# A change to a kernel

A Trainium2 kernel in Tile. Each change is traced through the code before it is run; then its result is given, and at the end why.

## The inputs

From the reference program:

~~~python
D_MODEL = 1024
BATCH = 1
SEQ = 1024
DEPTH = 1
DSA_PATTERNS = ((128, 1), (512, 4), (2048, 16))
DSA_GROUPS = 3
DSA_HEADS = 8
DSA_HEAD_DIM = 64
DSA_WIDTH = DSA_HEADS * DSA_HEAD_DIM
DSA_BLOCK = 128
ROPE_THETA = 10000.0
GDN_HEADS = 8
GDN_KEY_DIM = 64
GDN_VAL_DIM = 64
GDN_K_WIDTH = GDN_HEADS * GDN_KEY_DIM
GDN_V_WIDTH = GDN_HEADS * GDN_VAL_DIM
GDN_CONV = 4
GDN_CHUNK = 64
NORM_EPS = 1e-6
IN_SIZES = (
    DSA_GROUPS * 3 * DSA_WIDTH,
    DSA_WIDTH,
    2 * GDN_K_WIDTH + GDN_V_WIDTH,
    GDN_V_WIDTH,
    GDN_HEADS,
    GDN_HEADS,
    D_MODEL,
    D_MODEL,
)
IN_WIDTH = sum(IN_SIZES)
kernel_name = 'hybrid_dilated_attn_gated_deltanet_block'
_drawn_inputs = setup_inputs
def setup_inputs(seed: int = 0) -> dict:
    key = jax.random.key(seed)
    ks = jax.random.split(key, 12)
    f32 = jnp.float32
    x = jax.random.normal(ks[0], (BATCH, SEQ, D_MODEL), f32)
    norm_w = 1.0 + 0.05 * jax.random.normal(ks[1], (DEPTH, D_MODEL), f32)
    w_in = jax.random.normal(ks[2], (DEPTH, D_MODEL, IN_WIDTH), f32) * D_MODEL ** -0.5
    conv_w = jax.random.normal(ks[3], (DEPTH, GDN_CONV, 2 * GDN_K_WIDTH + GDN_V_WIDTH), f32) * GDN_CONV ** -0.5
    a_log = jnp.log(jax.random.uniform(ks[4], (DEPTH, GDN_HEADS), f32, 1.0, 16.0))
    dt_bias = 0.5 * jax.random.normal(ks[5], (DEPTH, GDN_HEADS), f32)
    gdn_norm_w = 1.0 + 0.05 * jax.random.normal(ks[6], (DEPTH, GDN_VAL_DIM), f32)
    w_up_a = jax.random.normal(ks[7], (DEPTH, DSA_WIDTH, D_MODEL), f32) * DSA_WIDTH ** -0.5
    w_up_b = jax.random.normal(ks[8], (DEPTH, GDN_V_WIDTH, D_MODEL), f32) * GDN_V_WIDTH ** -0.5
    w_out = jax.random.normal(ks[9], (DEPTH, D_MODEL, D_MODEL), f32) * D_MODEL ** -0.5
    final_norm_w = 1.0 + 0.05 * jax.random.normal(ks[10], (D_MODEL,), f32)
    return {'x': x, 'norm_w': norm_w, 'w_in': w_in, 'conv_w': conv_w, 'a_log': a_log,
            'dt_bias': dt_bias, 'gdn_norm_w': gdn_norm_w, 'w_up_a': w_up_a, 'w_up_b': w_up_b,
            'w_out': w_out, 'final_norm_w': final_norm_w}
def setup_inputs(seed=0):
    import zlib
    import numpy as np
    out = dict(_drawn_inputs(seed))
    spreads = {}
    factors = {'gdn_norm_w': 3.654}
    for name, (base, spread) in spreads.items():
        noise = np.random.default_rng([zlib.crc32(name.encode()), seed]).standard_normal(out[name].shape)
        drawn = base * np.exp(spread * noise) if base else spread * noise
        out[name] = jnp.asarray(drawn.astype(out[name].dtype))
    for name, factor in factors.items():
        out[name] = (out[name] * factor).astype(out[name].dtype)
    return out
~~~

## The kernel

This version passes the check below. Parts that the changes do not touch are left out, as marked.

~~~python
from contextlib import ExitStack
import numpy as np
import concourse.bass as bass
import concourse.tile as tile
from concourse import mybir
from concourse._compat import with_exitstack
F32 = mybir.dt.float32
F16 = mybir.dt.float16
BF16 = mybir.dt.bfloat16
AF = mybir.ActivationFunctionType
ALU = mybir.AluOpType
AX = mybir.AxisListType
PSUM = bass.MemoryType.PSUM
S = 1024
D = 1024
KT = 8
EPS = 1e-6
H_SCALE = 16.0
W_SCALE = 256.0
P_SCALE = 1.0 / (H_SCALE * W_SCALE)
NEG = -1.0e30
U_ATT = 0
U_GDN = 18
U_Z = 24
U_GATE = 28
N_UNITS = 36
def att_unit(g, hs, what):
    return U_ATT + (g * 2 + hs) * 3 + what
def gdn_unit(hb, what):
    return U_GDN + hb * 3 + what
@with_exitstack
def hybrid_block(ctx: ExitStack, tc: tile.TileContext, A, dbg=None):
    nc = tc.nc
    V, SC, PE, GP = nc.vector, nc.scalar, nc.tensor, nc.gpsimd
    def dump(name, ap):
        if dbg and name in dbg:
            nc.sync.dma_start(out=dbg[name], in_=ap)
    def STT(out, in0, scalar, in1, op0, op1, eng=None):
        (eng or V).scalar_tensor_tensor(out, in0, scalar, in1, op0=op0, op1=op1)
    def TT(out, in0, in1, op, eng=None):
        (eng or V).tensor_tensor(out, in0, in1, op)
    base = ctx.enter_context(tc.tile_pool(name="base", bufs=1))
    ps = ctx.enter_context(tc.tile_pool(name="ps", bufs=1, space=PSUM))
    def bank(tag, bufs):
        return ps.tile([128, 512], F32, name=f"ps_{tag}", tag=tag, bufs=bufs)
    start = [ctx.enter_context(ExitStack()) for _ in range(2)]
    wst = ctx.enter_context(tc.tile_pool(name="wst", bufs=1))
    sp = start[0].enter_context(tc.tile_pool(name="start", bufs=1))
    spr = start[1].enter_context(tc.tile_pool(name="startr", bufs=1, side="right"))
    xs = [(sp if i < 2 else spr).tile([128, KT, 256], F32, name=f"xs{i}") for i in range(4)]
    def load_x(i):
        for c in range(2):
            nc.sync.dma_start(out=xs[i][:, 4 * c:4 * c + 4], in_=A["xT"][i, :, 4 * c:4 * c + 4])
    load_x(0)
    cons = base.tile([128, A["cons"].shape[1]], F32, name="cons")
    nc.sync.dma_start(out=cons, in_=A["cons"])
    off = [0]
    def part(n):
        off[0] += n
        return cons[:, off[0] - n:off[0]]
    ident = part(128)
    later = part(128)
    upto = part(128)
    ones = part(128)
    half_ind = part(2)
    upto64 = part(64)
    hide64 = part(64)
    normw = part(KT)
    convw = part(48).rearrange("p (c j) -> p c j", j=4)
    alog = part(8)
    dtb = part(8)
    gnw = part(1)
    hide_b = base.tile([128, 64], BF16, name="hide_b")
    ident_b = base.tile([128, 128], BF16, name="ident_b")
    cw = base.tile([128, 12, 4], F32, name="cw")
    V.tensor_copy(hide_b, hide64)
    V.tensor_copy(ident_b, ident)
    V.tensor_scalar(cw, convw, 0.5 * P_SCALE, None, op0=ALU.mult)
    epsc = base.tile([128, 1], F32, name="epsc")
    V.memset(epsc, EPS)
    onec = base.tile([128, 1], F32, name="onec")
    V.memset(onec, 1.0)
    h_hi = base.tile([128, KT, S], F16, name="h_hi", tag="h_hi")
    h_lo = base.tile([128, KT, S], F16, name="h_lo", tag="h_lo")
    nw16 = base.tile([128, KT], F32, name="nw16")
    V.tensor_scalar(nw16, normw, H_SCALE, None, op0=ALU.mult)
    first = base.tile([128, 1], F32, name="first")
    SC.activation(first, epsc, AF.Sqrt)
    def split_w(src, hi, lo):
        n = hi.shape[2]
        for c in range(2):
            with tc.high_priority():
                st = wst.tile([128, 4, n], F32, name="wstage", tag="wstage", bufs=2)
                nc.gpsimd.dma_start(out=st, in_=src[:, 4 * c:4 * c + 4])
                SC.activation(hi[:, 4 * c:4 * c + 4], st, AF.Copy, scale=W_SCALE)
                STT(lo[:, 4 * c:4 * c + 4], st, W_SCALE, hi[:, 4 * c:4 * c + 4], ALU.mult, ALU.subtract)
    def load_unit(src):
        with tc.high_priority():
            hi = wst.tile([128, KT, 256], F16, name="whi", tag="whi", bufs=2)
            lo = wst.tile([128, KT, 256], F16, name="wlo", tag="wlo", bufs=2)
        split_w(src, hi, lo)
        return hi, lo
    last_mm = [None]
    def mm3(out, w, mov, ks=range(KT), first=True, last=True):
        wh, wl = w
        mh, ml = mov
        ks = list(ks)
        for i, k in enumerate(ks):
            PE.matmul(out, lhsT=wh(k), rhs=mh(k), start=first and i == 0, stop=False, skip_group_check=True)
            PE.matmul(out, lhsT=wh(k), rhs=ml(k), start=False, stop=False, skip_group_check=True)
            last_mm[0] = PE.matmul(out, lhsT=wl(k), rhs=mh(k), start=False, stop=last and i == len(ks) - 1,
                                   skip_group_check=True).ins
    def proj_cs(w, ct, hf):
        hi, lo = w
        p = bank("mm", 3)
        cs, ts = slice(ct * 128, ct * 128 + 128), slice(hf * 512, hf * 512 + 512)
        mm3(p, (lambda k: hi[:, k, cs], lambda k: lo[:, k, cs]),
            (lambda k: h_hi[:, k, ts], lambda k: h_lo[:, k, ts]))
        return p
    rr = base.tile([128, 8], F32, name="rr")
    diag = base.tile([128, 2, 128], F32, name="diag")
    def split_h(i):
        pr = bank("G", 2)
        for c in range(4):
            sq = sp.tile([128, 2, 256], F32, name="sq", tag="sq", bufs=2)
            SC.activation(sq, xs[i][:, 2 * c:2 * c + 2], AF.Square)
            for k in range(2):
                for tt in range(2):
                    PE.matmul(pr[:, tt:tt + 1], lhsT=sq[:, k, tt * 128:tt * 128 + 128], rhs=ones[:, 0:1],
                              start=(c == 0 and k == 0 and tt == 0), stop=(c == 3 and k == 1), skip_group_check=True)
        r = rr[:, 2 * i:2 * i + 2]
        SC.activation(r, pr[:, 0:2], AF.Sqrt, bias=epsc, scale=1.0 / D)
        V.reciprocal(r, r)
        TT(diag, ident[:, None, :].to_broadcast([128, 2, 128]), r[:, :, None].to_broadcast([128, 2, 128]), ALU.mult)
        pb = bank("G", 2)
        PE.matmul(pb[:, :256], lhsT=ones, rhs=diag.rearrange("p a b -> p (a b)"), start=True, stop=True)
        sl = slice(i * 256, i * 256 + 256)
        for k0 in range(0, KT, 4):
            x = xs[i][:, k0:k0 + 4]
            TT(x, x, pb[:, None, :256].to_broadcast([128, 4, 256]), ALU.mult)
            for k in range(k0, k0 + 4):
                SC.activation(h_hi[:, k, sl], xs[i][:, k], AF.Copy, scale=nw16[:, k:k + 1])
                STT(h_lo[:, k, sl], xs[i][:, k], nw16[:, k:k + 1], h_hi[:, k, sl], ALU.mult, ALU.subtract)
    w_first = [load_unit(A["w"][att_unit(2, 0, 0)])]
    load_x(1)
    split_h(0)
    w_first.append(load_unit(A["w"][att_unit(2, 0, 1)]))
    load_x(2)
    load_x(3)
    for i in range(1, 4):
        split_h(i)
    for e in start:
        e.close()
    dram = {}
    for g in (1, 2):
        for hs in range(2):
            dram[g, hs] = tc.dram_tile([S, 264], F32, name=f"og{g}{hs}")
    o4 = ctx.enter_context(tc.tile_pool(name="o4", bufs=1))
    oT = {}
    def new_oT(br, ct, pool):
        oT[br, ct] = pool.tile([128, S], F32, name=f"oT{br}{ct}", tag=f"oT{br}", bufs=5)
    kp_ = ctx.enter_context(ExitStack())
    kp = kp_.enter_context(tc.tile_pool(name="keys", bufs=1, side="right"))
    kT = [kp.tile([128, 16, 64], F32, name=f"kT{c}") for c in range(4)]
    att = ctx.enter_context(ExitStack())
    ap = att.enter_context(tc.tile_pool(name="att", bufs=1, side="right"))
    ropex = ctx.enter_context(ExitStack())
    rp = ropex.enter_context(tc.tile_pool(name="rope", bufs=1))
    tabs = rp.tile([128, 2, S], F32, name="tabs")
    nc.sync.dma_start(out=tabs, in_=A["tabs"])
    amask = ap.tile([128, 384], F32, name="amask")
    nc.sync.dma_start(out=amask, in_=A["amask"])
    DIL = (1, 4, 8)
    def rope_half(g, pt, hf, ab):
        d = DIL[g]
        ts = slice(hf * 512, hf * 512 + 512)
        with tc.high_priority():
            for ct in range(2):
                x = rp.tile([128, 512], F32, name="rx", tag=f"rx{ct}", bufs=2)
                SC.copy(x, ab[ct])
                ab[ct] = x
            cos, sin = tabs[:, 0, ts], tabs[:, 1, ts]
            for n, (u, v, op) in (("A", (0, 1, ALU.subtract)), ("B", (1, 0, ALU.add))):
                t1 = rp.tile([128, 512], F32, name="rt1", tag="rt1", bufs=1)
                t2 = rp.tile([128, 512], F32, name="rt2", tag="rt2", bufs=1)
                TT(t1, ab[u], cos, ALU.mult)
                TT(t2, ab[v], sin, ALU.mult)
                o = rp.tile([128, 512], F32, name="ro", tag="ro", bufs=2)
                TT(o, t1, t2, op)
                ov = o.rearrange("p (n r) -> p r n", r=d)
                nn = 512 // d
                dst = [pt[n + x].rearrange("p (r n) -> p r n", r=d)[:, :, hf * nn:hf * nn + nn]
                       for x in "hl"]
                SC.copy(dst[0], ov)
                TT(dst[1], ov, dst[0], ALU.subtract)
    def rope_out(pt, pieces):
        with tc.high_priority():
            for name, dst in pieces:
                for hd in range(4):
                    for o in dst(hd):
                        nc.sync.dma_start(out=o, in_=pt[name][32 * hd:32 * hd + 32])
    def rope_tiles():
        return {n: rp.tile([128, S], F16, name=f"pc{n}", tag=f"pc{n}", bufs=1) for n in ("Ah", "Al", "Bh", "Bl")}
    def rope_unit(g, w, pieces):
        pt = rope_tiles()
        for hf in range(2):
            rope_half(g, pt, hf, [proj_cs(w, ct, hf) for ct in range(2)])
        rope_out(pt, pieces)
    def rope_first(g, ws, pieces):
        pts = [rope_tiles(), {}]
        for n in "AB":
            both = ap.tile([128, 2, S], F16, name=f"pk{n}", tag="Vh" if n == "A" else "Vl", bufs=2)
            pts[1][n + "h"], pts[1][n + "l"] = both[:, 0], both[:, 1]
        for hf in range(2):
            ab = [[bank("mm", 3), bank("mm", 3)], [bank("S", 2), bank("S", 2)]]
            for qt in range(2):
                ts = slice(hf * 512 + qt * 256, hf * 512 + qt * 256 + 256)
                for (hi, lo), banks in zip(ws, ab):
                    for ct in range(2):
                        cs = slice(ct * 128, ct * 128 + 128)
                        mm3(banks[ct][:, qt * 256:qt * 256 + 256], (lambda k: hi[:, k, cs], lambda k: lo[:, k, cs]),
                            (lambda k: h_hi[:, k, ts], lambda k: h_lo[:, k, ts]), first=(qt == 0))
            for pt, banks in zip(pts, ab):
                rope_half(g, pt, hf, banks)
        for pt, pc in zip(pts, pieces):
            rope_out(pt, pc)
    def att_proj(g, hs):
        Q = ap.tile([128, 4, S], F16, name="Qs", tag="Qs", bufs=2)
        K = ap.tile([128, 4, S], F16, name="Ks", tag="Ks", bufs=2)
        Kl = ap.tile([128, 2, S], F16, name="Kl", tag="Kl", bufs=2)
        def qrow(base_even, base_odd):
            return lambda hd: [Q[b:b + 32, hd] for b in [base_even if hd % 2 == 0 else base_odd]]
        q_out = [("Ah", qrow(0, 64)), ("Bh", qrow(32, 96)), ("Al", qrow(64, 0)), ("Bl", qrow(96, 32))]
        k_out = [
            ("Ah", lambda hd: [K[0:32, hd], K[64:96, hd]]),
            ("Bh", lambda hd: [K[32:64, hd], K[96:128, hd]]),
            ("Al", lambda hd: [Kl[64 * (hd % 2):64 * (hd % 2) + 32, hd // 2]]),
            ("Bl", lambda hd: [Kl[64 * (hd % 2) + 32:64 * (hd % 2) + 64, hd // 2]]),
        ]
        if g == 2 and hs == 0:
            rope_first(g, w_first, [q_out, k_out])
        else:
            rope_unit(g, load_unit(A["w"][att_unit(g, hs, 0)]), q_out)
            rope_unit(g, load_unit(A["w"][att_unit(g, hs, 1)]), k_out)
        wh, wl = load_unit(A["w"][att_unit(g, hs, 2)])
        Vh = ap.tile([128, 8, 256], F16, name="Vh", tag="Vh", bufs=2)
        Vl = ap.tile([128, 8, 256], F16, name="Vl", tag="Vl", bufs=2)
        def tok(h, k, j):
            if g == 0:
                return h[:, k, j * 128:j * 128 + 128]
            if g == 1:
                return h[:, k].rearrange("p (n r) -> p r n", r=4)[:, j // 2, 128 * (j % 2):128 * (j % 2) + 128]
            return h[:, k].rearrange("p (n r) -> p r n", r=8)[:, j]
        for jj in range(4):
            p = bank("mm", 3)
            for u in range(2):
                j = 2 * jj + u
                mm3(p[:, u * 256:u * 256 + 256], (lambda k: tok(h_hi, k, j), lambda k: tok(h_lo, k, j)),
                    (lambda k: wh[:, k], lambda k: wl[:, k]), first=(u == 0))
            with tc.high_priority():
                vh = Vh[:, 2 * jj:2 * jj + 2].rearrange("p a b -> p (a b)")
                vl = Vl[:, 2 * jj:2 * jj + 2].rearrange("p a b -> p (a b)")
                SC.activation(vh, p, AF.Copy, scale=H_SCALE * P_SCALE)
                STT(vl, p, H_SCALE * P_SCALE, vh, ALU.mult, ALU.subtract)
        return Q, K, Kl, Vh, Vl
    cexp = 0.125 / (H_SCALE * H_SCALE)
    def att_run(g, hs, ts):
        Q, K, Kl, Vh, Vl = ts
        for j in range(8):
            if g == 0:
                kb = [j - 1, j] if j else [j]
            elif g == 1:
                kb = [j - 1, j] if j % 2 else [j]
            else:
                kb = [j]
            nk = len(kb)
            mask = amask[:, 256 - 128 * nk:256] if g < 2 else amask[:, 256:384]
            osb = ap.tile([128, 264], F32, name="osb", tag="osb", bufs=3)
            po = bank("O", 1)
            for par in range(2):
                psc = bank("S", 2)
                for u in range(2):
                    hd = 2 * u + par
                    out = psc[:, u * 256:u * 256 + 128 * nk]
                    ks = slice(kb[0] * 128, kb[0] * 128 + 128 * nk)
                    qs = slice(j * 128, j * 128 + 128)
                    rows = slice(64 * par, 64 * par + 64)
                    PE.matmul(out, lhsT=Q[:, hd, qs], rhs=K[:, hd, ks], start=(u == 0), stop=False,
                              skip_group_check=True)
                    PE.matmul(out, lhsT=Q[rows, hd, qs], rhs=Kl[rows, u, ks], start=False, stop=True,
                              skip_group_check=True)
                pt = bank("G", 2)
                sm = ap.tile([128, 2, 256], F32, name="sm", tag="sm", bufs=2)
                P = sm
                for u in range(2):
                    hd = 2 * u + par
                    V.tensor_tensor_reduce(sm[:, u, :128 * nk], psc[:, u * 256:u * 256 + 128 * nk], mask,
                                           -cexp, -NEG, ALU.add, ALU.min, accum_out=osb[:, 256 + hd:257 + hd])
                for u in range(2):
                    hd = 2 * u + par
                    SC.activation(P[:, u, :128 * nk], sm[:, u, :128 * nk], AF.Exp, bias=osb[:, 256 + hd:257 + hd],
                                  scale=-1.0, accum_out=osb[:, 260 + hd:261 + hd])
                    for i in range(nk):
                        c = (u * nk + i) * 128
                        PE.transpose(pt[:, c:c + 128], P[:, u, i * 128:i * 128 + 128], ident)
                n = 256 * nk
                th = ap.tile([128, 512], F16, name="th", tag="th", bufs=2)
                tl = ap.tile([128, 512], F16, name="tl", tag="tl", bufs=2)
                SC.copy(th[:, :n], pt[:, :n])
                TT(tl[:, :n], pt[:, :n], th[:, :n], ALU.subtract)
                for u in range(2):
                    hd = 2 * u + par
                    out = po[:, hd * 64:hd * 64 + 64]
                    vs = slice(hd * 64, hd * 64 + 64)
                    for i, b in enumerate(kb):
                        c = slice((u * nk + i) * 128, (u * nk + i) * 128 + 128)
                        PE.matmul(out, lhsT=th[:, c], rhs=Vh[:, b, vs], start=(hd == 0 and i == 0), stop=False,
                                  skip_group_check=True)
                        PE.matmul(out, lhsT=th[:, c], rhs=Vl[:, b, vs], start=False, stop=False,
                                  skip_group_check=True)
                        PE.matmul(out, lhsT=tl[:, c], rhs=Vh[:, b, vs], start=False, stop=(i == nk - 1),
                                  skip_group_check=True)
            SC.copy(osb[:, :256], po[:, :256])
            if g == 1:
                dst = dram[g, hs].rearrange("(n r) c -> r n c", r=4)[j // 2, 128 * (j % 2):128 * (j % 2) + 128]
                nc.sync.dma_start(out=dst, in_=osb)
            elif g == 2:
                nc.sync.dma_start(out=dram[g, hs].rearrange("(n r) c -> r n c", r=8)[j], in_=osb)
            else:
                combine(hs, j, osb)
    def combine(hs, j, osb):
        rows = slice(j * 128, j * 128 + 128)
        og = ap.tile([128, 2, 264], F32, name="og", tag="og", bufs=2)
        for i, g in enumerate((1, 2)):
            nc.sync.dma_start(out=og[:, i], in_=dram[g, hs][rows])
        md = ap.tile([128, 3, 8], F32, name="md", tag="md", bufs=2)
        V.tensor_copy(md[:, 0], osb[:, 256:264])
        V.tensor_copy(md[:, 1:3], og[:, :, 256:264])
        sml = ap.tile([128, 3, 4], F32, name="sml", tag="sml", bufs=2)
        f = ap.tile([128, 3, 4], F32, name="f", tag="f", bufs=2)
        mx = ap.tile([128, 3, 4], F32, name="mx", tag="mx", bufs=2)
        TT(mx[:, 0], md[:, 0, :4], md[:, 1, :4], ALU.min)
        TT(mx[:, 0], mx[:, 0], md[:, 2, :4], ALU.min)
        TT(sml, md[:, :, :4], mx[:, 0:1].to_broadcast([128, 3, 4]), ALU.subtract)
        SC.activation(f, sml, AF.Exp, scale=-1.0)
        TT(sml, f, md[:, :, 4:8], ALU.mult)
        TT(mx[:, 1], sml[:, 0], sml[:, 1], ALU.add)
        TT(mx[:, 1], mx[:, 1], sml[:, 2], ALU.add)
        V.reciprocal(mx[:, 2], mx[:, 1])
        STT(f, f, 1.0 / H_SCALE, mx[:, 2:3].to_broadcast([128, 3, 4]), ALU.mult, ALU.mult)
        def hv(x):
            return x.rearrange("p (h v) -> p h v", v=64)
        for i, src in ((1, og[:, 0, :256]), (2, og[:, 1, :256]), (0, osb[:, :256])):
            TT(hv(src), hv(src), f[:, i, :, None].to_broadcast([128, 4, 64]), ALU.mult)
        acc = ap.tile([128, 256], F32, name="acc", tag="acc", bufs=2)
        TT(acc, og[:, 0, :256], og[:, 1, :256], ALU.add)
        TT(acc, acc, osb[:, :256], ALU.add)
        pt = bank("G", 2)
        for c in range(2):
            PE.transpose(pt[:, c * 128:c * 128 + 128], acc[:, c * 128:c * 128 + 128], ident)
        for c in range(2):
            SC.copy(oT["a", 2 * hs + c][:, rows], pt[:, c * 128:c * 128 + 128])
    for g in (2, 1, 0):
        for hs in range(2):
            ts = att_proj(g, hs)
            if g == 0 and hs == 1:
                ropex.close()
            if g == 0:
                for c in range(2):
                    new_oT("a", 2 * hs + c, o4)
            att_run(g, hs, ts)
    for ct in range(4):
        dump(f"oTa{ct}", oT["a", ct])
    att.close()
    gctx = ctx.enter_context(ExitStack())
    gp = gctx.enter_context(tc.tile_pool(name="gdn", bufs=1, side="right"))
    pctx = ctx.enter_context(ExitStack())
    pp_ = pctx.enter_context(tc.tile_pool(name="gpre", bufs=1))
    p2_ = pctx.enter_context(tc.tile_pool(name="gpre2", bufs=1))
    def bc(x, n):
        return x[..., None].to_broadcast(list(x.shape) + [n])
    wba = pp_.tile([128, KT, 16], F32, name="wba")
    nc.sync.dma_start(out=wba, in_=A["w_ba"])
    wbah = pp_.tile([128, KT, 16], F16, name="wbah")
    wbal = pp_.tile([128, KT, 16], F16, name="wbal")
    SC.activation(wbah, wba, AF.Copy, scale=W_SCALE)
    STT(wbal, wba, W_SCALE, wbah, ALU.mult, ALU.subtract)
    ba = pp_.tile([128, 8, 16], F32, name="ba")
    pba = bank("mm", 3)
    for t in range(8):
        tk = slice(t * 128, t * 128 + 128)
        mm3(pba[:, t * 16:t * 16 + 16], (lambda k: h_hi[:, k, tk], lambda k: h_lo[:, k, tk]),
            (lambda k: wbah[:, k], lambda k: wbal[:, k]), first=(t == 0))
    SC.activation(ba, pba[:, :128].rearrange("p (t c) -> p t c", c=16), AF.Copy, scale=P_SCALE)
    beta = gp.tile([128, 8, 8], F32, name="beta")
    gg = gp.tile([128, 8, 8], F32, name="gg")
    tmpa = pp_.tile([128, 8, 8], F32, name="tmpa")
    SC.activation(beta, ba[:, :, 0:8], AF.Exp, scale=-1.0)
    V.tensor_scalar(beta, beta, 1.0, None, op0=ALU.add)
    V.reciprocal(beta, beta)
    TT(gg, ba[:, :, 8:16], dtb[:, None, :].to_broadcast([128, 8, 8]), ALU.add)
    STT(tmpa, gg, -1.0, gg, ALU.mult, ALU.max)
    SC.activation(tmpa, tmpa, AF.Exp, scale=-1.0)
    SC.activation(tmpa, tmpa, AF.Ln, bias=onec)
    STT(gg, gg, 0.0, tmpa, ALU.max, ALU.add)
    ea = pp_.tile([128, 8], F32, name="ea")
    SC.activation(ea, alog, AF.Exp)
    STT(gg, gg, -1.0, ea[:, None, :].to_broadcast([128, 8, 8]), ALU.mult, ALU.mult)
    eG = gp.tile([128, 8, 8], F32, name="eG")
    eGl = gp.tile([128, 8, 8], F32, name="eGl")
    dec = gp.tile([128, 8, 2, 4], F32, name="dec")
    pg = bank("G", 2)
    ggf = gg.rearrange("p t h -> p (t h)")
    PE.matmul(pg[:, 0:64], lhsT=upto, rhs=ggf, start=True, stop=True, skip_group_check=True)
    PE.matmul(pg[:, 64:128], lhsT=later, rhs=ggf, start=False, stop=True, skip_group_check=True)
    gx = pp_.tile([128, 8, 2, 8], F32, name="gx")
    for c2 in range(2):
        V.tensor_scalar(gx[:, :, c2], gg, half_ind[:, c2:c2 + 1], None, op0=ALU.mult)
    ones64 = pp_.tile([128, 64], F32, name="ones64")
    V.memset(ones64, 1.0)
    for h2 in range(2):
        PE.matmul(pg[64 * h2:64 * h2 + 64, 128:192], lhsT=ones64,
                  rhs=gx.rearrange("p t c (q e) -> p (t c) q e", e=2)[:, :, :, h2],
                  start=False, stop=True, skip_group_check=True)
    SC.activation(eG.rearrange("p t h -> p (t h)"), pg[:, 0:64], AF.Exp)
    SC.activation(eGl.rearrange("p t h -> p (t h)"), pg[:, 64:128], AF.Exp)
# ... lines 427 to 429 left out
    qT = [gp.tile([128, 16, 64], F32, name=f"qT{c}") for c in range(4)]
    E = [gp.tile([128, 8, 2, 2, 64], F32, name=f"E{hb}") for hb in range(2)]
    MT = [gp.tile([128, 8, 2, 2, 64], F32, name=f"MT{hb}") for hb in range(2)]
    Rv = gp.tile([128, 8, 8, 64], F32, name="Rv")
    kss = gp.tile([128, 8, 8], F32, name="kss")
    qss = gp.tile([128, 8, 8], F32, name="qss")
    rk = gp.tile([128, 8, 8], F32, name="rk")
    rq = gp.tile([128, 8, 8], F32, name="rq")
    brk = gp.tile([128, 8, 8], F32, name="brk")
    bgk = gp.tile([128, 8, 8], F32, name="bgk")
    def conv_silu(hb, what, c, w, dst):
        cidx = 4 * what + 2 * hb + c
        xp = None
        for hf in range(2):
            p = proj_cs(w, c, hf)
            with tc.high_priority():
                xc = pp_.tile([128, 515], F32, name="xc", tag="xc", bufs=2)
                if hf == 0:
                    V.memset(xc[:, 0:3], 0.0)
                else:
                    V.tensor_copy(xc[:, 0:3], xp[:, 512:515])
                SC.copy(xc[:, 3:515], p)
                a = pp_.tile([128, 512], F32, name="ca", tag="ca", bufs=2)
                V.tensor_scalar(a, xc[:, 3:515], cw[:, cidx, 3:4], None, op0=ALU.mult)
                for j in (2, 1, 0):
                    STT(a, xc[:, j:j + 512], cw[:, cidx, j:j + 1], a, ALU.mult, ALU.add)
                th = pp_.tile([128, 512], F32, name="cth", tag="cth", bufs=1)
                SC.activation(th, a, AF.Tanh)
                STT(dst[:, 8 * hf:8 * hf + 8].rearrange("p c i -> p (c i)"), th, 1.0, a, ALU.add, ALU.mult)
            xp = xc
    def rnorm(dst, ssum, post):
        tt = p2_.tile([128, 8, 4], F32, name="rn", tag="rn", bufs=2)
        SC.activation(tt, ssum, AF.Sqrt, bias=epsc)
        V.reciprocal(dst, tt)
        if post != 1.0:
            V.tensor_scalar(dst, dst, post, None, op0=ALU.mult)
    def heads_h2(x):
        return x.rearrange("p t (q e) -> p t e q", e=2)
    def decay(hb):
        gh = heads_h2(gg[:, :, 4 * hb:4 * hb + 4])
        for t in range(8):
            gm = p2_.tile([128, 2, 2, 64], F32, name="gm", tag="gm", bufs=1)
            TT(gm, bc(gh[:, t], 64), upto64[:, None, None, :].to_broadcast([128, 2, 2, 64]), ALU.mult)
            p = bank("G", 2)
            PE.matmul(p[:, :256], lhsT=later, rhs=gm.rearrange("p a b c -> p (a b c)"), start=True, stop=False)
            PE.matmul(p[:, :256], lhsT=ident_b, rhs=hide_b[:, None, :].to_broadcast([128, 4, 64]),
                      start=False, stop=True)
            SC.activation(E[hb][:, t].rearrange("p a b c -> p (a b c)"), p[:, :256], AF.Exp)
    def sumsq(hb, src, dst):
        for t in range(8):
            p = bank("G", 2)
            for c in range(2):
                PE.transpose(p[:, c * 128:c * 128 + 128],
                             src[2 * hb + c][:, 2 * t:2 * t + 2].rearrange("p c i -> p (c i)"), ident)
            sq = p2_.tile([128, 4, 64], F32, name="gsq", tag="gsq", bufs=1)
            SC.activation(sq, p[:, :256].rearrange("p (h c) -> p h c", c=64), AF.Square)
            V.tensor_reduce(dst[:, t, 4 * hb:4 * hb + 4], sq, AX.X, ALU.add)
    def pairs(hb, src, dst):
        for t0 in (0, 4):
            for h2 in range(2):
                p = bank("G", 2)
                rows = slice(64 * h2, 64 * h2 + 64)
                for tt in range(4):
                    for c in range(2):
                        for c2 in range(2):
                            ch = 2 * (t0 + tt) + c2
                            o = (tt * 2 + c) * 64
                            PE.matmul(p[64 * c2:64 * c2 + 64, o:o + 64], lhsT=kT[2 * hb + c][rows, ch],
                                      rhs=src[2 * hb + c][rows, ch], start=(tt == 0 and c == 0), stop=True,
                                      skip_group_check=True)
                fl = lambda x: x[:, t0:t0 + 4, h2].rearrange("p t q i -> p t (q i)")
                TT(fl(dst), p.rearrange("p (t m) -> p t m", t=4), fl(E[hb]), ALU.mult)
    def keys_side(hb):
        hsl = slice(4 * hb, 4 * hb + 4)
        sumsq(hb, kT, kss)
        rnorm(rk[:, :, hsl], kss[:, :, hsl], 1.0)
        TT(brk[:, :, hsl], rk[:, :, hsl], beta[:, :, hsl], ALU.mult)
        TT(bgk[:, :, hsl], brk[:, :, hsl], eG[:, :, hsl], ALU.mult)
        pack = p2_.tile([128, 2, 8, 4], F32, name="pack", tag="pack", bufs=1)
        for i, x in enumerate((brk, rk)):
            V.tensor_copy(pack[:, i].rearrange("p t (e q) -> p t e q", e=2), heads_h2(x[:, :, hsl]))
        pp = bank("G", 2)
        PE.transpose(pp[0:64, 0:128], pack.rearrange("p a t h -> p (a t h)"), ident)
        packT = p2_.tile([64, 128], F32, name="packT", tag="packT", bufs=1)
        SC.copy(packT, pp[0:64, 0:128])
        sc_d = tc.dram_tile([2, 4, 32, 32], F32, name=f"sc_d{hb}")
        for i in range(2):
            nc.sync.dma_start(out=sc_d[i].rearrange("k n i -> n k i"),
                              in_=packT[32 * i:32 * i + 32].rearrange("p (k i) -> p k i", i=32))
        bsc = p2_.tile([128, 2, 32], F32, name="bsc", tag="bsc", bufs=2)
        nc.sync.dma_start(out=bsc, in_=sc_d.rearrange("a k n i -> (k n) a i"))
        pairs(hb, kT, MT[hb])
        m_d = tc.dram_tile([4, 32, 32, 32], F32, name=f"m_d{hb}")
        for kb in range(4):
            b = kb % 2
            nc.sync.dma_start(out=m_d[kb].rearrange("n j i -> j n i"),
                              in_=MT[hb][32 * kb:32 * kb + 32].rearrange("p t e q i -> p (t e q) i")[:, :, 32 * b:32 * b + 32])
        return m_d, bsc
    def solve(hb, m_d, bsc):
        As = p2_.tile([128, 32, 32], F32, name="As", tag="As", bufs=1)
# ... lines 530 to 532 left out
        X = p2_.tile([128, 32, 32], F32, name="X", tag="X", bufs=1)
        GP.memset(X, 0.0)
        GP.memset(X.rearrange("p a b -> p (a b)")[:, ::33], 1.0)
        for k in range(31):
            n = 31 - k
            tmp = p2_.tile([128, 256], F32, name="stmp", tag="stmp", bufs=1)
# ... lines 539 to 542 left out
        T1 = p2_.tile([128, 32, 32], F32, name="T1", tag="As", bufs=1)
# ... lines 544 to 550 left out
    def merge(hb, u_d, t_d):
        U = MT[hb]
        T1p = p2_.tile([128, 8, 4, 32], F32, name="T1p", tag="T1p", bufs=1)
# ... lines 554 to 560 left out
        for t in range(8):
# ... lines 562 to 568 left out
            Y = p2_.tile([128, 4, 32], F32, name="Y", tag="Y", bufs=2)
# ... lines 570 to 584 left out
    def values(hb):
        w = load_unit(A["w"][gdn_unit(hb, 2)])
        for c in range(2):
            vT = p2_.tile([128, 16, 64], F32, name="vT", tag="vT", bufs=1)
# ... lines 589 to 606 left out
    def gate_unit(i, out):
        br, u = ("a", i) if i < 4 else ("b", i - 4)
        w = load_unit(A["w"][U_GATE + i])
        for c in range(2):
            for hf in range(2):
                p = proj_cs(w, c, hf)
                with tc.high_priority():
                    out(br, 2 * u + c, hf, p)
    def gate_spill(br, dt, hf, p):
        if hf == 0:
            gsp[br, dt] = tc.dram_tile([128, S], F32, name=f"gsp{br}{dt}")
        t = pp_.tile([128, 512], F32, name="gst", tag="gst", bufs=2)
        SC.activation(t, p, AF.Tanh, scale=0.5 * P_SCALE)
        nc.sync.dma_start(out=gsp[br, dt][:, hf * 512:hf * 512 + 512], in_=t)
    def gate_keep(pool, tag, bufs):
        def f(br, dt, hf, p):
            if hf == 0:
                sig[br, dt] = pool.tile([128, S], F32, name=f"sg{br}{dt}", tag=tag, bufs=bufs)
            SC.activation(sig[br, dt][:, hf * 512:hf * 512 + 512], p, AF.Tanh, scale=0.5 * P_SCALE)
        return f
# ... lines 627 to 646 left out
    cp = cctx.enter_context(tc.tile_pool(name="chain", bufs=1, side="right"))
    Sb = cp.tile([128, 4, 128], F32, name="Sb")
    V.memset(Sb, 0.0)
    oss = gp.tile([128, 8, 8], F32, name="oss")
    ob = Rv
    def pv(x):
        return x.rearrange("p (h v) -> p h v", v=64)
    for t in range(8):
# ... lines 655 to 658 left out
        kdec = cp.tile([128, 8, 64], F32, name="kdec", tag="kdec", bufs=1)
        TT(kdec, pv(pkt), bc(eGl[:, t], 64), ALU.mult)
        oq = cp.tile([128, 8, 64], F32, name="oq", tag="oq", bufs=1)
        vn = cp.tile([128, 8, 64], F32, name="vn", tag="vn", bufs=2)
        for c2 in range(2):
# ... lines 664 to 673 left out
            z = cp.tile([128, 8, 64], F32, name="z", tag="z", bufs=1)
# ... lines 675 to 697 left out
        sq = cp.tile([128, 8, 64], F32, name="gsq2", tag="gsq2", bufs=1)
        SC.activation(sq, ob[:, t], AF.Square)
        V.tensor_reduce(oss[:, t], sq, AX.X, ALU.add)
    fac = gp.tile([128, 8, 8], F32, name="fac")
    TT(fac, rq, rq, ALU.mult)
    STT(fac, fac, 1.0 / 64.0, oss, ALU.mult, ALU.mult)
    SC.activation(fac, fac, AF.Sqrt, bias=epsc)
# ... lines 705 to 710 left out
    fp = ctx.enter_context(tc.tile_pool(name="fin", bufs=1))
    fpa = ctx.enter_context(tc.tile_pool(name="fina", bufs=1))
    fpb = ctx.enter_context(tc.tile_pool(name="finb", bufs=1))
    osp = {}
    def z_branch(br, u0, pool):
        for u in range(2):
            w = load_unit(A["w"][U_Z + u0 + u])
            for c in range(2):
                ct = 2 * u + c
                n = pool.tile([128, 2, S], F16, name=f"os{br}{ct}", tag=f"oT{br}", bufs=5)
                for hf in range(2):
                    ts = slice(hf * 512, hf * 512 + 512)
                    p = proj_cs(w, c, hf)
                    gate = fp.tile([128, 512], F32, name="zs", tag="zs", bufs=2)
                    with tc.high_priority():
                        th = fp.tile([128, 512], F32, name="zt", tag="zt", bufs=1)
# ... lines 727 to 738 left out
    fp2 = ctx.enter_context(tc.tile_pool(name="fin2", bufs=1))
# ... lines 740 to 742 left out
    for br, dt in gsp:
        sig[br, dt] = fp2.tile([128, S], F32, name=f"sg{br}{dt}", tag="sg2", bufs=N2)
        nc.sync.dma_start(out=sig[br, dt], in_=gsp[br, dt])
    for ct in range(4):
        new_oT("b", ct, fp2)
    for t in range(8):
        ot = fp2.tile([128, 512], F32, name="ot", tag="ot", bufs=2)
        nc.sync.dma_start(out=ot, in_=dram["ob"][t * 128:t * 128 + 128])
        p = bank("G", 2)
        for ct in range(4):
            PE.transpose(p[:, ct * 128:ct * 128 + 128], ot[:, ct * 128:ct * 128 + 128], ident)
        for ct in range(4):
            SC.activation(oT["b", ct][:, t * 128:t * 128 + 128], p[:, ct * 128:ct * 128 + 128],
                          AF.Copy, scale=gnw)
    for ct in range(4):
        dump(f"oTb{ct}", oT["b", ct])
    z_branch("b", 2, fp2)
    m_hi = base.tile([128, KT, S], F16, name="m_hi", tag="h_hi")
    m_lo = base.tile([128, KT, S], F16, name="m_lo", tag="h_lo")
    wo_hi = fp2.tile([128, KT, D], F16, name="wo_hi")
    wo_lo = fp2.tile([128, KT, D], F16, name="wo_lo")
# ... lines 764 to 787 left out
    fw = fpa.tile([128, D], F32, name="fw", tag="sg1", bufs=2)
    nc.sync.dma_start(out=fw, in_=A["fnw"])
    for t in range(8):
        tk = slice(t * 128, t * 128 + 128)
        xr = fp2.tile([128, D], F32, name="xr", tag="sg2", bufs=N2)
        nc.sync.dma_start(out=xr, in_=A["x"][tk])
        ss = fp2.tile([128, 4], F32, name="ss", tag="ss", bufs=2)
        junk = fp2.tile([128, 512], F32, name="junk", tag="sg2", bufs=N2)
# ... lines 796 to 807 left out
def _constants():
# ... lines 809 to 825 left out
    tabs = np.stack([np.tile(np.cos(ang).T, (4, 1)), np.tile(np.sin(ang).T, (4, 1))], axis=1) * sc
# ... lines 827 to 851 left out
def _layout(x, norm_w, w_in, conv_w, a_log, dt_bias, gdn_norm_w, w_up_a, w_up_b, w_out, final_norm_w):
# ... lines 853 to 856 left out
    cons = np.concatenate([
# ... lines 858 to 862 left out
        np.tile(np.asarray(gdn_norm_w)[0], 2).reshape(128, 1),
# ... lines 864 to 880 left out
def kernel(**inputs):
    import concourse.bacc as _bacc
    from concourse.bass_utils import run_bass_kernel_spmd as _run
    arrays = _layout(**inputs)
    nc = _bacc.Bacc("TRN2", target_bir_lowering=False, num_devices=1)
    aps = {n: nc.dram_tensor(f"in_{n}", a.shape, mybir.dt.from_np(a.dtype), kind="ExternalInput").ap()
           for n, a in arrays.items()}
    aps["out"] = nc.dram_tensor("out_0", (S, D), F32, kind="ExternalOutput").ap()
    with tile.TileContext(nc) as tc:
        hybrid_block(tc, aps)
    r = _run(nc, [{f"in_{n}": a for n, a in arrays.items()}], core_ids=[0])
    return r.results[0]["out_0"].reshape(1, S, D)
~~~

## The check

Each version is built for the chip and then run in the instruction-level simulator with its race detector on. The run must end, and the outputs must be finite and agree with the reference within bounds. A version can fail by a data race, a semaphore race, a deadlock, NaN or inf, wrong values, a read of memory that it has not written, or a refusal by the build. The simulator fills memory that was never written with NaN and refuses most reads of bytes that still belong to an earlier tile. Tile gives a tile its slot at its first write; tiles of one tag take their slots in the order in which the code first writes them, while other ready work may be reordered; a deadlock over slots is found when the kernel is built. The race detector takes semaphore waits and drains, with what follows from them, as order. Queue order serves between TensorE's matmuls and transposes, except in the row-tile case below; on another engine it does not order a compute instruction's write after an earlier compute instruction's read, whatever the distance. It also counts as data races, when nothing orders them, two engines on one PSUM bank and 32-partition quadrant, reads included; two matmuls from different row tiles of one tiling mode into one bank and quadrant; and two Pool instructions in which different Q7 cores both read or both write the same 16 partitions, the cores being counted from each operand's start partition. A wait on an engine's compute instruction covers its earlier compute instructions. Most reads of SBUF or PSUM bytes last written under another tensor's name are refused, padding included.

## Change 1, to the kernel above

~~~diff
--- before.py
+++ after.py
@@ -86,18 +86,25 @@
     V.tensor_scalar(nw16, normw, H_SCALE, None, op0=ALU.mult)
     first = base.tile([128, 1], F32, name="first")
     SC.activation(first, epsc, AF.Sqrt)
+    def load_w(src, c, n=256, eng=None):
+        st = wst.tile([128, 4, n], F32, name="wstage", tag="wstage", bufs=2)
+        (eng or nc.gpsimd).dma_start(out=st, in_=src[:, 4 * c:4 * c + 4])
+        return st
+    def w_hi(st, hi, c):
+        SC.activation(hi[:, 4 * c:4 * c + 4], st, AF.Copy, scale=W_SCALE)
+    def w_lo(st, hi, lo, c):
+        STT(lo[:, 4 * c:4 * c + 4], st, W_SCALE, hi[:, 4 * c:4 * c + 4], ALU.mult, ALU.subtract)
     def split_w(src, hi, lo):
-        n = hi.shape[2]
         for c in range(2):
             with tc.high_priority():
-                st = wst.tile([128, 4, n], F32, name="wstage", tag="wstage", bufs=2)
-                nc.gpsimd.dma_start(out=st, in_=src[:, 4 * c:4 * c + 4])
-                SC.activation(hi[:, 4 * c:4 * c + 4], st, AF.Copy, scale=W_SCALE)
-                STT(lo[:, 4 * c:4 * c + 4], st, W_SCALE, hi[:, 4 * c:4 * c + 4], ALU.mult, ALU.subtract)
+                st = load_w(src, c, hi.shape[2])
+                w_hi(st, hi, c)
+                w_lo(st, hi, lo, c)
+    def unit_tiles():
+        return [wst.tile([128, KT, 256], F16, name=n, tag=n, bufs=2) for n in ("whi", "wlo")]
     def load_unit(src):
         with tc.high_priority():
-            hi = wst.tile([128, KT, 256], F16, name="whi", tag="whi", bufs=2)
-            lo = wst.tile([128, KT, 256], F16, name="wlo", tag="wlo", bufs=2)
+            hi, lo = unit_tiles()
         split_w(src, hi, lo)
         return hi, lo
     last_mm = [None]
@@ -119,46 +126,84 @@
         return p
     rr = base.tile([128, 8], F32, name="rr")
     diag = base.tile([128, 2, 128], F32, name="diag")
-    def split_h(i):
+    def square(i, c):
+        sq = sp.tile([128, 4, 256], F32, name="sq", tag="sq", bufs=2)
+        SC.activation(sq, xs[i][:, 4 * c:4 * c + 4], AF.Square)
+        TT(sq[:, 0:2], sq[:, 0:2], sq[:, 2:4], ALU.add)
+        return sq
+    def rstd(i, a, b):
+        TT(a[:, 0:2], a[:, 0:2], b[:, 0:2], ALU.add)
+        TT(a[:, 0], a[:, 0], a[:, 1], ALU.add)
         pr = bank("G", 2)
-        for c in range(4):
-            sq = sp.tile([128, 2, 256], F32, name="sq", tag="sq", bufs=2)
-            SC.activation(sq, xs[i][:, 2 * c:2 * c + 2], AF.Square)
-            for k in range(2):
-                for tt in range(2):
-                    PE.matmul(pr[:, tt:tt + 1], lhsT=sq[:, k, tt * 128:tt * 128 + 128], rhs=ones[:, 0:1],
-                              start=(c == 0 and k == 0 and tt == 0), stop=(c == 3 and k == 1), skip_group_check=True)
+        for tt in range(2):
+            PE.matmul(pr[:, tt:tt + 1], lhsT=a[:, 0, tt * 128:tt * 128 + 128], rhs=ones[:, 0:1],
+                      start=(tt == 0), stop=True, skip_group_check=True)
         r = rr[:, 2 * i:2 * i + 2]
         SC.activation(r, pr[:, 0:2], AF.Sqrt, bias=epsc, scale=1.0 / D)
         V.reciprocal(r, r)
         TT(diag, ident[:, None, :].to_broadcast([128, 2, 128]), r[:, :, None].to_broadcast([128, 2, 128]), ALU.mult)
         pb = bank("G", 2)
         PE.matmul(pb[:, :256], lhsT=ones, rhs=diag.rearrange("p a b -> p (a b)"), start=True, stop=True)
+        return pb
+    def scale_x(i, pb, c):
+        x = xs[i][:, 4 * c:4 * c + 4]
+        TT(x, x, pb[:, None, :256].to_broadcast([128, 4, 256]), ALU.mult)
+    def split_h(i, c):
         sl = slice(i * 256, i * 256 + 256)
-        for k0 in range(0, KT, 4):
-            x = xs[i][:, k0:k0 + 4]
-            TT(x, x, pb[:, None, :256].to_broadcast([128, 4, 256]), ALU.mult)
-            for k in range(k0, k0 + 4):
-                SC.activation(h_hi[:, k, sl], xs[i][:, k], AF.Copy, scale=nw16[:, k:k + 1])
-                STT(h_lo[:, k, sl], xs[i][:, k], nw16[:, k:k + 1], h_hi[:, k, sl], ALU.mult, ALU.subtract)
-    w_first = [load_unit(A["w"][att_unit(2, 0, 0)])]
+        for k in range(4 * c, 4 * c + 4):
+            SC.activation(h_hi[:, k, sl], xs[i][:, k], AF.Copy, scale=nw16[:, k:k + 1])
+            STT(h_lo[:, k, sl], xs[i][:, k], nw16[:, k:k + 1], h_hi[:, k, sl], ALU.mult, ALU.subtract)
+    def quarter(p, w, ct, i):
+        cs, ts = slice(ct * 128, ct * 128 + 128), slice(i * 256, i * 256 + 256)
+        mm3(p[:, i % 2 * 256:i % 2 * 256 + 256], (lambda k: w[0][:, k, cs], lambda k: w[1][:, k, cs]),
+            (lambda k: h_hi[:, k, ts], lambda k: h_lo[:, k, ts]), first=(i % 2 == 0))
+    src = [A["w"][att_unit(2, 0, i)] for i in range(2)]
+    w_first = [unit_tiles(), unit_tiles()]
+    stage = [load_w(src[0], c, eng=nc.sync) for c in range(2)]
     load_x(1)
-    split_h(0)
-    w_first.append(load_unit(A["w"][att_unit(2, 0, 1)]))
+    stage += [load_w(src[1], c, eng=nc.sync) for c in range(2)]
     load_x(2)
     load_x(3)
-    for i in range(1, 4):
-        split_h(i)
-    for e in start:
+    qk = [[bank("mm", 3), bank("mm", 3)], [bank("S", 2), bank("S", 2)]]
+    with tc.manual_schedule(engines={nc.vector.engine, nc.scalar.engine, nc.tensor.engine}):
+        pb = rstd(0, square(0, 0), square(0, 1))
+        w_hi(stage[0], w_first[0][0], 0)
+        w_lo(stage[0], *w_first[0], 0)
+        w_hi(stage[1], w_first[0][0], 1)
+        scale_x(0, pb, 0)
+        split_h(0, 0)
+        w_lo(stage[1], *w_first[0], 1)
+        scale_x(0, pb, 1)
+        split_h(0, 1)
+        for i in range(4):
+            if i < 2:
+                for ct in range(2):
+                    quarter(qk[0][ct], w_first[0], ct, i)
+                quarter(qk[1][0], w_first[1], 0, i)
+            if i < 3:
+                sq = []
+                for c in range(2):
+                    if i == 0:
+                        w_hi(stage[2 + c], w_first[1][0], c)
+                        w_lo(stage[2 + c], *w_first[1], c)
+                    sq.append(square(i + 1, c))
+                pb = rstd(i + 1, *sq)
+            if i < 2:
+                quarter(qk[1][1], w_first[1], 1, i)
+            if i < 3:
+                for c in range(2):
+                    scale_x(i + 1, pb, c)
+                    split_h(i + 1, c)
+    for e in reversed(start):
         e.close()
+    o4 = ctx.enter_context(tc.tile_pool(name="o4", bufs=1))
+    oT = {}
+    def new_oT(br, ct, pool):
+        oT[br, ct] = pool.tile([128, S], F32, name=f"oT{br}{ct}", tag=f"oT{br}", bufs=5)
     dram = {}
     for g in (1, 2):
         for hs in range(2):
             dram[g, hs] = tc.dram_tile([S, 264], F32, name=f"og{g}{hs}")
-    o4 = ctx.enter_context(tc.tile_pool(name="o4", bufs=1))
-    oT = {}
-    def new_oT(br, ct, pool):
-        oT[br, ct] = pool.tile([128, S], F32, name=f"oT{br}{ct}", tag=f"oT{br}", bufs=5)
     kp_ = ctx.enter_context(ExitStack())
     kp = kp_.enter_context(tc.tile_pool(name="keys", bufs=1, side="right"))
     kT = [kp.tile([128, 16, 64], F32, name=f"kT{c}") for c in range(4)]
@@ -211,17 +256,15 @@
         for n in "AB":
             both = ap.tile([128, 2, S], F16, name=f"pk{n}", tag="Vh" if n == "A" else "Vl", bufs=2)
             pts[1][n + "h"], pts[1][n + "l"] = both[:, 0], both[:, 1]
-        for hf in range(2):
-            ab = [[bank("mm", 3), bank("mm", 3)], [bank("S", 2), bank("S", 2)]]
-            for qt in range(2):
-                ts = slice(hf * 512 + qt * 256, hf * 512 + qt * 256 + 256)
-                for (hi, lo), banks in zip(ws, ab):
-                    for ct in range(2):
-                        cs = slice(ct * 128, ct * 128 + 128)
-                        mm3(banks[ct][:, qt * 256:qt * 256 + 256], (lambda k: hi[:, k, cs], lambda k: lo[:, k, cs]),
-                            (lambda k: h_hi[:, k, ts], lambda k: h_lo[:, k, ts]), first=(qt == 0))
-            for pt, banks in zip(pts, ab):
-                rope_half(g, pt, hf, banks)
+        for pt, banks in zip(pts, qk):
+            rope_half(g, pt, 0, banks)
+        ab = [[bank("mm", 3), bank("mm", 3)], [bank("S", 2), bank("S", 2)]]
+        for i in (2, 3):
+            for w, banks in zip(ws, ab):
+                for ct in range(2):
+                    quarter(banks[ct], w, ct, i)
+        for pt, banks in zip(pts, ab):
+            rope_half(g, pt, 1, banks)
         for pt, pc in zip(pts, pieces):
             rope_out(pt, pc)
     def att_proj(g, hs):
~~~

### Trace

1. The hunks in diff order.
 - `split_w` is divided into `load_w`, `w_hi` and `w_lo`. Tag `wstage` still has 2 slots of [128,4,n] F32, and `load_w` can take another DMA queue.
 - `unit_tiles` makes the `whi` and `wlo` tiles (2 slots each). `load_unit` uses it.
 - `square`, `rstd`, `scale_x` and the new `split_h(i, c)` replace the old `split_h`. `sq` becomes [128,4,256] with 2 slots, and `pr` and `pb` use tag `G` (2 banks).
 - `quarter` writes one 256-column half of a bank.
 - The start section makes `w_first` from two `unit_tiles()`, makes four stages over sync, and allocates `qk` (2 `mm` banks, 2 `S` banks). It orders Vector, Scalar and TensorE work inside `tc.manual_schedule`.
 - `start` is closed in reverse, and `o4` moves ahead of `dram`.
 - `rope_first` takes half 0 from `qk` and computes only quarters 2 and 3.

2. Loader helpers. `split_w` still does, per c, a DMA, a Scalar copy to `hi` and a Vector `STT` to `lo`, under high priority, with n taken from `hi.shape[2]`. The default queue stays gpsimd. For later units the same bytes move in the same order. The two tiles from `unit_tiles` carry tags `whi` and `wlo`, 2 slots, shape [128,8,256] F16, as before. This hunk is equivalent for its old callers.

3. Norm sums. `square(i, c)` squares k tiles 4c..4c+3, and `TT(sq[:, 0:2], sq[:, 0:2], sq[:, 2:4], ALU.add)` folds four planes to two. For c=0, plane 0 holds k0+k2 and plane 1 holds k1+k3; for c=1, k4+k6 and k5+k7. `rstd` adds b into a, then plane 1 into plane 0, so `a[:, 0]` holds all eight. Both inputs of each `TT` start at partition 0, so the two-quadrant warning on the Trainium skill's VectorE page does not apply. The output coincides exactly with in0. Two matmuls then reduce over partitions into columns 0 and 1 of `pr`: tt=0 starts the bank, and tt=1 finds a clear bit and overwrites. The value equals the old one up to rounding.

4. Could slots of `sq` or `G` lock under the fixed order? `sq`: a(0) and b(0) fill both slots. Their last reads are the `TT` and the matmuls in `rstd(0)`, all before `square(1, 0)`. `G`: pr(0), pb(0); pr(1) needs the Sqrt read of pr(0), and pb(1) needs pb(0) free, whose last read `scale_x(0, pb, 1)` stands before the loop. On the middle trip i=1, pr(2) and pb(2) need pr(1) and pb(1), whose last reads are the Sqrt and `scale_x(1, pb, 1)` of trip 0. On i=2 the pattern repeats; i=3 emits nothing. No slot cycle arises.

5. Could `wstage` lock? Stages 0 and 1 take both slots. Stage 2 waits for `w_lo(stage[0], ...)`, which needs x tile 0 only through the instructions queued ahead of it, and `load_x(0)` was issued first. Stage 3 waits for `w_lo(stage[1], ...)`. If sync stays in order, loads of x2 and x3 come after, and nothing that frees stages 0 or 1 needs them. That suspicion closes, provided `manual_schedule` only fixes the order on the three named engines.

6. Who writes each weight tile before its first read? For `w_first[0]`: `w_hi(stage[0], w_first[0][0], 0)`, `w_lo(stage[0], *w_first[0], 0)`, then the c=1 pair, all ahead of the loop. Trip i=0 reads it in `quarter(qk[0][ct], w_first[0], ct, i)`; all k 0..7 are written. This half is sound. `h_hi` and `h_lo` columns 0..255 are written by `split_h(0, 0)` and `split_h(0, 1)`, also ahead.

7. For `w_first[1]`: the only writers are `w_hi(stage[2 + c], w_first[1][0], c)` and `w_lo(stage[2 + c], *w_first[1], c)`, under `if i == 0:` in the second block of the loop. On trip i=0 the first block runs before it and ends with `quarter(qk[1][0], w_first[1], 0, i)`. Its `mm3` reads `w[0][:, k, 0:128]` and `w[1][:, k, 0:128]` for k=0..7. That is 24 matmuls whose stationary operand no earlier line has written.

8. Does something else order the writer first? Dependencies follow code order: a read with no earlier write gets no read-after-write wait, and the later `w_hi` becomes a write after that read. `manual_schedule` pins TensorE work in the written order and adds no producer. `load_w` filled `stage[2]` and `stage[3]`, which are other tiles, and no printed line preloads `w_first[1]`; the two `unit_tiles()` calls write nothing. So the suspicion does not close. A slot is given at the first write, so at this read the tile has no written contents at all. The read is certain on every schedule.

9. How it is met. At i=0 the four quarters should be qk[0][0], qk[0][1], qk[1][0], qk[1][1]. The last, `quarter(qk[1][1], w_first[1], 1, i)`, comes after the writes and is sound; only qk[1][0] stands too early. Columns 0..255 of that bank would be computed from bytes never written, so it is a read before write in the first instance, with NaN only as a consequence. A builder that rejects a read of a slotless tile would show it at build time.

10. Remaining places. Quarter 0 starts its bank and quarter 1 writes columns 256..511 without start, overwriting under clear bits as the Trainium skill's PSUM page describes. In `rope_first`, `qk` is copied out by `rope_half` before `ab` needs its slots; the `mm` third bank serves one, and the S banks follow the copies. `sq` doubles from 4 to 8 KiB per partition in a phase with ample room. `sp` lies left and `spr` right, so the close order is harmless.

11. Weighing. Ring, slot and value checks close; the fault of step 7 is certain. The forecast is that the version fails by reading `w_first[1]` at trip i=0 before any write to it. A build-time refusal or deadlock for the slotless tile is the less likely form.

Verdict before the run: it reads memory that it has not written, or goes out of bounds (chance of passing: 4 in 100).

### Result

The version read memory that it had not written, or went out of bounds.

~~~text
RuntimeError: Attempt to read data for sbuf tensor whi_98 (id: 24) accessed memory that's uninitialized
~~~

## Trying a fix

Step 7 found this fault: on trip i=0 `quarter(qk[1][0], w_first[1], 0, i)` precedes every write of `w_first[1]`. The message's `whi_98` (id 24) is a `whi` tile; since `w_first[0]` is written before its reads, it is the high half of `w_first[1]`.

~~~diff
--- before.py
+++ after.py
@@ -180,5 +180,4 @@
                 for ct in range(2):
                     quarter(qk[0][ct], w_first[0], ct, i)
-                quarter(qk[1][0], w_first[1], 0, i)
             if i < 3:
                 sq = []
@@ -188,4 +187,6 @@
                         w_lo(stage[2 + c], *w_first[1], c)
                     sq.append(square(i + 1, c))
+                if i < 2:
+                    quarter(qk[1][0], w_first[1], 0, i)
                 pb = rstd(i + 1, *sq)
             if i < 2:
~~~

Both stages are now split before the moved quarter. The TensorE order stays `qk[0][0]`, `qk[0][1]`, `qk[1][0]`, `rstd`, `qk[1][1]`, and no Vector or Scalar instruction moves. Stages 2 and 3 need slots freed by `w_lo` of stages 0 and 1, all earlier, so the new wait closes no cycle. No tile is added. What remains is a second fault that the early stop hid, in the pool layout or the fixed schedule, which seems less likely than a pass. Chance of passing: 85 in 100.

The patched version passed the check.

The pass confirms that `quarter(qk[1][0], w_first[1], 0, i)` had only lacked its writers in code order; it shows nothing on a chip, where the patched version was not run. The patch cures the fault: the matmuls now have conversions to wait for. Each engine's written order stays that of change 1, so no part is given up and no order beyond the data's need is added. `quarter(qk[1][1], w_first[1], 1, i)` already stood late enough.

## Why change 1 failed

The deciding rule is the check's refusal of unwritten reads, together with the code's order: a read that precedes every write has no producer to wait for. Before the change, `load_unit` made the tiles and converted into them in one call, and both calls stood ahead of `rope_first`. A chip would be harmed too: that quarter would multiply whatever bytes the slot held, giving wrong keys, since `w_first[1]` feeds `k_out` (not run).

The trace in hindsight. The verdict before the run was right. Step 7 decided it, and its count of 24 matmuls (8 k times 3) holds; step 8 holds as well. The result settles the doubt in steps 9 and 11: the build did not refuse the tile read before its first write, and the simulator reported the read. The patched version keeps the `sq`, `G` and `wstage` tags and the order of their uses and passes, which agrees with the slot checks of steps 4 and 5. Step 5's proviso about `manual_schedule` remained an assumption about the builder.

To carry over. When a load helper is split into allocation, DMA and conversion, and the calls are interleaved by hand, check for each consumer that the conversion writing its tile stands earlier in the code, on the first trip of the loop above all.
